# A change to a kernel

A Trainium2 kernel in raw Bass. Each change is traced through the code before it is run; then its result is given, and at the end why.

## The inputs

From the reference program:

~~~python
D_MODEL = 1024
BATCH = 1
SEQ = 256
DEPTH = 1
HEAD_DIM = 64
GRID_W = 64
NA_HEADS = 8
NA_WIN_ROWS = 8
NA_WIN_COLS = 16
NA_QCOL_BLOCK = 16
NA_KCOL_BLOCK = NA_QCOL_BLOCK + NA_WIN_COLS
DIL_CONFIGS = ((128, 1), (512, 4), (2048, 16))
DIL_HEADS_PER_GROUP = 4
DIL_N_GROUPS = len(DIL_CONFIGS)
DIL_QBLOCK = 64
ROT_DIM = HEAD_DIM // 4
ROPE_THETA = 500000.0
NA_WIDTH = NA_HEADS * HEAD_DIM
DIL_WIDTH = DIL_N_GROUPS * DIL_HEADS_PER_GROUP * HEAD_DIM
DIL_OUT_WIDTH = DIL_HEADS_PER_GROUP * HEAD_DIM
IN_WIDTH = 3 * NA_WIDTH + 3 * DIL_WIDTH + 2 * D_MODEL
PEER_HEADS = 8
PEER_NKEYS = 128
PEER_NEXPERTS = PEER_NKEYS * PEER_NKEYS
PEER_QDIM = 256
PEER_TOPK = 16
PEER_CHUNK = 256
PLE_DIM = 256
RMS_EPS = 1e-6
CHUNK = 64
Q_BLOCK = 128
MIX_WIDTH = D_MODEL
POOL_WIDTH = MIX_WIDTH // 2
POOL_WINDOWS = (2, 4, 8, 16)
POOL_GROUPS = len(POOL_WINDOWS)
POOL_GROUP_DIM = POOL_WIDTH // POOL_GROUPS
ATTN_WIDTH = MIX_WIDTH - POOL_WIDTH
DIFF_HEAD_DIM = 64
D_FF = 2816
EPS = 1e-6
def setup_inputs(seed=0):
    out = dict(first_inputs(seed))
    for name, value in second_inputs(seed + 1).items():
        if name != "x":
            out[name + "_2"] = value
    return out
def setup_inputs(seed=0):
    import zlib
    import numpy as np
    out = dict(_drawn_inputs(seed))
    spreads = {}
    factors = {'qk_norm_na': 3.072,
     'qk_norm_dil': 3.832,
     'norm_ple': 5.058,
     'lambda_q1_2': 2.919,
     'conv_b_2': 5.147,
     'pool_scale_2': 2.752,
     'attn_norm_g_2': 3.005,
     'norm_ffn_g_2': 3.534}
    for name, (base, spread) in spreads.items():
        noise = np.random.default_rng([zlib.crc32(name.encode()), seed]).standard_normal(out[name].shape)
        drawn = base * np.exp(spread * noise) if base else spread * noise
        out[name] = jnp.asarray(drawn.astype(out[name].dtype))
    for name, factor in factors.items():
        out[name] = (out[name] * factor).astype(out[name].dtype)
    return out
~~~

## The kernel

This version passes the check below. Parts that the changes do not touch are left out, as marked.

~~~python
import math
from contextlib import ExitStack
import numpy as np
import concourse.bass as bass
from concourse import mybir
T = 256
# ... lines 7 to 12 stand in the diff
LISTED = 28
BESIDE = 76
# ... lines 15 to 17 left out
for _n, _w in (("nmix", 8), ("nffn", 8), ("nple", 8), ("nmix2", 8), ("nffn2", 8), ("nfin", 8),
# ... lines 19 to 21 left out
    COLS[_n] = (_at, _w)
    _at += _w
# ... lines 24 to 30 stand in the diff
C1 = {}
_at = 0
for _n, _w in (("mna", 64), ("cosd", 256), ("sind", 256), ("mg0", 512), ("mg1", 256), ("mg2", 256)):
    C1[_n] = (_at, _w)
    _at += _w
# ... lines 36 to 38 left out
for _n, _w in (("mdf", 384), ("mean", 1536)):
    C2[_n] = (_at, _w)
    _at += _w
# ... lines 42 to 46 left out
for _n, _k, _m in DENSE:
# ... lines 48 to 58 left out
def low_on_dve(n):
# ... lines 60 to 63 left out
    if AFTER <= n < SLOT0["wo2"] + 2 * NE:
        return n in (AFTER + 5, *(SLOT0["w_in2"] + 2 * NE + i for i in (1, 2, 3)))
    return n % 2 == 1 and n >= AFTER
def peer_steps():
    u = 0
    while u < ROUTED:
        if u == ROUTED - 2:
# ... lines 71 to 79 stand in the diff
    while u < NE:
        if u >= NE - 4:
# ... lines 82 to 85 left out
    for j in range(NE):
        while ahead < min(j + 4, NE):
            yield "a", ahead
            ahead += 1
# ... lines 90 to 95 stand in the diff
                ("qs", 7), ("va", 1), ("stat", 0), ("va", 2), ("ft", 0), ("va", 3), ("fk", 0))
    for n in range(12):
# ... lines 98 to 131 left out
def gates_before(u):
    n = 0
    for what, i in peer_steps():
        if what == "g":
            n += 1
        elif what == "u" and i == u:
            return n
def slots_before(m):
    n = 0
    for what, i in peer_steps():
# ... lines 142 to 145 left out
class Count:
# ... lines 147 to 153 left out
    def up(self, name, *keys, by=1):
        self.n[name] = self.n.get(name, 0) + by
        for k in keys:
            self.value[k] = (name, self.n[name])
        return self.sem(name), by
    def at(self, *key):
        if self.dry and key not in self.value:
            return None, 0
        name, n = self.value[key]
        return self.sem(name), n
    def again(self):
        self.dry, self.n = False, {}
class Dry:
    def then_inc(self, *a):
        return self
    def op(self, *a, **k):
# ... lines 170 to 176 stand in the diff
    def wait_ge(self, sem, v):
        if v > 0 and self.seen.get(id(sem), 0) < v:
            self.seen[id(sem)] = v
            self.e.wait_ge(sem, v)
def build(nc, A):
    f32 = mybir.dt.float32
    u32 = mybir.dt.uint32
# ... lines 184 to 192 left out
    with ctx:
        K = Count(lambda name: ctx.enter_context(nc.semaphore(name)))
        up, at, place = K.up, K.at, K.place
        class Arena:
            def __init__(self):
                self.ctx = ExitStack()
            def take(self, name, w, dt=f32):
                return self.ctx.enter_context(nc.sbuf_tensor(name, [128, w], dt))[:, :]
            def close(self):
                self.ctx.close()
# ... lines 203 to 212 left out
        RS = top_.take("RS", 256)
        ar = Arena()
        HFt = ar.take("HF", 2048)
        ar.close()
        ar = Arena()
        oh = [ar.take(f"oh{i}", 1024).rearrange("p (b j n) -> p b j n", b=2, j=4) for i in range(2)]
        ar.close()
        asp = [top_.take(f"asp{i}", 512, f32r) for i in range(4)]
        PS = ctx.enter_context(nc.psum_tensor("PS", [128, 4096], f32))
        XT = XTt.rearrange("p (c t) -> p c t", c=8)
        HF = HFt.rearrange("p (c t) -> p c t", c=8)
        HS = HSt.rearrange("p (s c t) -> p s c t", s=2, c=8)
        ar = Arena()
# ... lines 226 to 231 left out
        ar = Arena()
# ... lines 233 to 254 left out
        ar.close()
        ar = Arena()
        mrg = ar.take("mrg", 4096, f32r).rearrange("p (s c t) -> p s c t", s=2, c=8)
        ar.close()
# ... lines 259 to 269 stand in the diff
        Ssc = ar.take("Ssc", 4096).rearrange("p (a c n) -> p a c n", a=2, c=16)
        top = ar.take("top", 512).rearrange("p (a c n) -> p a c n", a=2, c=16)
        ixu = ar.take("ixu", 512).bitcast(u32).rearrange("p (a c n) -> p a c n", a=2, c=16)
# ... lines 273 to 275 left out
        posu = ar.take("posu", 256).bitcast(u32).rearrange("p (a h n) -> p a h n", a=2, h=8)
        abu = ar.take("abu", 1024).bitcast(u32).rearrange("p (b a h n) -> p b a h n", b=4, a=2, h=8)
# ... lines 278 to 280 left out
        sel = ar.take("sel", 768).rearrange("p (b a n) -> p b a n", b=3, a=2)
        ssum = ar.take("ssum", 32).rearrange("p (b a h) -> p b a h", b=2, a=2)
        ar.close()
        ar = Arena()
# ... lines 285 to 290 left out
        posf = ar.take("posf", 256)
        ang = ar.take("ang", 256)
# ... lines 293 to 299 stand in the diff
        v2 = ar.take("v2", 1024).rearrange("p (a n) -> p a n", a=2)
        mixT = ar.take("mixT", 4096, f32r).rearrange("p (s c t) -> p s c t", s=2, c=8)
# ... lines 302 to 308 left out
        rs2 = ar.take("rs2", 40).rearrange("p (b a n) -> p b a n", b=5, a=2)
        rT = ar.take("rT", 2)
# ... lines 311 to 317 stand in the diff
        ex.close()
        ar = Arena()
        actT = ar.take("actT", 44 * 256, f32r).rearrange("p (s c t) -> p s c t", s=2, c=22)
        ub = [ar.take(f"ub{i}", 512) for i in range(3)]
        ar.close()
        def bank(i, w=512):
            return PS[:, 512 * i:512 * i + w]
        def psum(*key):
            return bank(place.get(key, 0))
        def col(name, i=0, w=1):
            return CL[:, COLS[name][0] + i:COLS[name][0] + i + w]
        def con(name):
            if name in COLS:
                return col(name, 0, COLS[name][1])
            return CC[:, C0[name][0]:C0[name][0] + C0[name][1]]
        def raw(n):
            return RAW[:, (n % NRAW) * 1024:(n % NRAW + 1) * 1024]
        def spl(n):
            at_ = (n % NSPL) * 2048
            return SPL[:, at_:at_ + 1024], SPL[:, at_ + 1024:at_ + 2048]
        ident = con("ident")
# ... lines 339 to 350 left out
        def bias_of(h, a):
            at_ = 384 * h + 128 * (1 - a)
# ... lines 353 to 363 left out
        PLAIN = 22
# ... lines 365 to 431 left out
        def pe_program(e):
            w = Once(e)
            used, turn, cur = {7: None}, {}, [0, 0]
            def take(ring, *key):
                banks = RINGS[ring]
                i = turn.get(ring, 0)
                turn[ring] = i + 1
                b = banks[i % len(banks)]
                if b in used:
                    w.wait_ge(*at("ev", *used[b]))
                used[b], place[key] = key, b
                return bank(b)
            def mm(out, l, r, start=True, stop=True, skip=False):
                return e.matmul(out, l, r, start=start, stop=stop, skip_group_check=skip)
            def mm3(out, l, r, start, stop, skip=False):
                mm(out, l[0], r[0], start, False, skip)
                mm(out, l[0], r[1], False, False, skip)
                return mm(out, l[1], r[0], False, stop, skip)
            def slot(d=0):
                w.wait_ge(*at("lo", cur[0] + d))
                hi, lo = spl(cur[0] + d)
# ... lines 453 to 469 left out
            def linear(tag, nch, kch, rhs, key, ring="lin", half=False, n0=0, pair=False, mid={}):
                hi = lo = ps = None
# ... lines 472 to 477 left out
                for n in range(n0, nch):
# ... lines 479 to 481 left out
                    for kk in range(kch):
                        b = cur[1] % 8
                        if b == 0:
                            hi, lo = slot()
# ... lines 486 to 497 left out
            def rhs_h(kk):
                return HS[:, 0, kk, :], HS[:, 1, kk, :]
# ... lines 500 to 519 left out
            def nat(tag, ring, X, key, j):
# ... lines 521 to 524 left out
                hi, lo = slot()
# ... lines 526 to 562 left out
            for what, i in first_steps():
# ... lines 564 to 580 left out
                elif what == "ft":
                    lo, n = ((8, 8), (28, 12))[i]
# ... lines 583 to 662 left out
            for n in range(17):
# ... lines 664 to 666 left out
                if n % 4 == 0 and n:
                    for a in range(2):
                        ps = take("scr", "sc", n // 4 - 1, a)
                        w.wait_ge(*at("keys"))
                        for j in range(4):
                            c = 4 * (n // 4 - 1) + j
                            w.wait_ge(*at("ev", "q", c))
                            t = mm(ps[:, j * 128:j * 128 + 128], qp[:, c, a * 128:a * 128 + 128], keysT[:, c % 2, :])
                        t.then_inc(*up("pe_key", ("full", "sc", n // 4 - 1, a)))
            acc_open = False
            for what, i in peer_steps():
                if what == "u":
                    hi, lo = slot()
# ... lines 680 to 688 stand in the diff
                        w.wait_ge(*at("selected"))
                        for b in range(3):
                            t = e.transpose(ps[:, b * 128:b * 128 + 128], sel[:, b, a, :], ident)
# ... lines 692 to 698 stand in the diff
                elif what == "v":
                    parts_v = [slot()]
# ... lines 701 to 705 left out
                    w.wait_ge(*at("apart", i))
                    if i == NE - 2:
                        last_v = parts_v
                        cur[0] += 1
                        continue
# ... lines 711 to 721 stand in the diff
                                           *[("used", cur[0]), ("used", cur[0] - 1), ("v", i)] * (c == 7)))
                    if i < NE - 1:
# ... lines 724 to 730 left out
            def mean(g):
# ... lines 732 to 737 left out
                mm(ps[:, 128:256], pN[:, 1, c:c + 128], m[:, 256:384], False, True).then_inc(
                    *up("pe_pool", ("full", "mean", g)))
            def pool_map(g):
# ... lines 741 to 743 left out
                mm(ps[:, 0:256], poolw[:, g, :], dT[:, g, :]).then_inc(*up("pe_pool", ("full", "pl", g)))
            for what, i in second_steps():
# ... lines 746 to 757 left out
                elif what == "rp":
                    ps = take("scr3", "rp", i)
                    w.wait_ge(*at("raw2", i))
                    mm(ps[:, 0:256], con("permr"), qk2[:, i, :]).then_inc(*up("pe_rotate", ("full", "rp", i)))
# ... lines 762 to 814 left out
            first = linear("up", PLAIN, 8, rhs_x(4), x_of(4), "fb", True, pair=True)
# ... lines 816 to 833 left out
        def act_program(e):
# ... lines 835 to 907 left out
            for what, i in first_steps():
# ... lines 909 to 923 left out
                elif what == "stat":
                    lo, hi = ((0, 16), (16, 40))[i]
# ... lines 926 to 969 left out
                elif what == "gn":
                    ps = psum("gn", i)[:, 0:256]
                    w.wait_ge(*at("gnraw", i))
                    e.activation(ps, ps, ACT.Sigmoid).then_inc(*up("act_copy", ("sgn", i)))
                    step()
                    w.wait_ge(*at("mixed", i))
                    e.activation(mrg[:, 0, i, :], ps, ACT.Copy).then_inc(*up("act_high", ("mhi", i)))
                    if i == 7:
                        warm(ACT.Sqrt)
            def square_x(j):
                def f(n):
                    if n == 0 and j > 1:
                        warm(ACT.Sqrt)
                    if j < 5:
                        if n == 0:
                            w.wait_ge(*at(*(("ev", "bdl", 7) if j == 1 else ("ev", "nat", 3, 1))))
                        if n < 7:
                            ps = psum("out" if j == 1 else "wo", n)[:, 0:256]
                            w.wait_ge(*at("xnew", j, n))
                            e.activation(HX[j][:, 0, n, :], ps, ACT.Copy, scale=col(GAINS[j], n)).then_inc(
                                *up("act_norm", ("xhi", j, n)))
                            e.activation(XT[:, n, :], ps, ACT.Copy).then_inc(*up("act_x", ("xt", j, n)))
                            e.activation(HF[:, n, :], ps, ACT.Square).then_inc(*up("act_square", ("sq", j, n)))
                            return
                        gained(j, n)
                    square(j, n)
                    if j == 5:
                        e.activation(fin[:, n, :], XT[:, n, :], ACT.Copy, scale=col("nfin", n)).then_inc(
                            *up("act_norm", ("fin", n)))
# ... lines 999 to 1008 left out
            for n in range(17):
                next(gq, None)
                if n % 4 == 0 and n:
                    for a in range(2):
                        c4 = n // 4 - 1
                        w.wait_ge(*at("full", "sc", c4, a))
# ... lines 1015 to 1038 stand in the diff
                        for k, dst in enumerate((sinr, cosr)):
                            w.wait_ge(*at("angle", k))
                            e.activation(dst, dst, ACT.Sin).then_inc(*up("act_sin", ("sin", k)))
                elif what == "g":
                    n = slots_before(i)
                    w.wait_ge(*at("full", "g", i))
                    w.wait_ge(*at("ev", "t3", 1))
# ... lines 1046 to 1051 stand in the diff
            split(AFTER + 1)
            split(AFTER + 2)
# ... lines 1054 to 1063 left out
            def pgate(n):
                if n < 8:
                    w.wait_ge(*at("pgs", n))
                    e.activation(pg[:, n, :], pg[:, n, :], ACT.Sigmoid).then_inc(*up("act_copy", ("sig", n)))
# ... lines 1068 to 1076 left out
            def raw2(n):
                w.wait_ge(*at("full", "qk2", n))
                e.activation(qk2[:, n, :], psum("qk2", n)[:, 0:256], ACT.Copy).then_inc(*up("act_copy", ("raw2", n)))
            def by_token2(pair):
                by_token("nat", pair, (v2 if pair < 2 else pN)[:, :, (pair % 2) * 256:(pair % 2) * 256 + 256], rT, "ev", "rT")
            def mean(g):
                w.wait_ge(*at("full", "mean", g))
                e.activation(dT[:, g, :], psum("mean", g)[:, 0:256], ACT.Copy).then_inc(*up("act_copy", ("ev", "mean", g)))
            def pool_high(g):
                w.wait_ge(*at("full", "pl", g))
                e.activation(mixT[:, 0, g, :], psum("pl", g)[:, 0:256], ACT.Copy, scale=col("psc", g)).then_inc(
                    *up("act_high", ("plhi", g)))
            def head_high(h):
                w.wait_ge(*at("headed", h))
                e.activation(mixT[:, 0, 4 + h, :], psum("rs2", h)[:, 0:256], ACT.Copy).then_inc(*up("act_high", ("mixhi", h)))
            segs = ((0, 128), (128, 384))
            for what, i in second_steps():
# ... lines 1094 to 1106 left out
                elif what == "exp":
# ... lines 1108 to 1110 left out
                    for k, (lo, hi) in enumerate(segs):
                        for n in range(2):
                            t = e.activation(sv[:, n, lo:hi], sv[:, n, lo:hi], ACT.Exp,
                                             bias=b[:, 2 * k + n:2 * k + n + 1],
                                             accum_out=b[:, 4 + 2 * k + n:5 + 2 * k + n])
# ... lines 1116 to 1180 left out
        def dve_program(e):
            w = Once(e)
            cur = [0, 0]
            def split(n):
                if n < NSLOT and low_on_dve(n):
                    hi, lo = spl(n)
                    w.wait_ge(*at("hi", n))
                    e.tensor_tensor(lo, raw(n), hi.bitcast(f32), ALU.subtract).then_inc(*up("dve_low", ("lo", n)))
            def low_of(hi, lo, x, *keys):
                return e.tensor_tensor(lo, x, hi.bitcast(f32), ALU.subtract).then_inc(*up("dve_part", *keys))
            def parts(hi, lo, x, *keys):
                e.tensor_copy(hi, x).then_inc(*up("dve_part", ("phi", *keys[0])))
                w.wait_ge(*at("phi", *keys[0]))
                return low_of(hi, lo, x, *keys)
# ... lines 1195 to 1263 left out
            for what, i in first_steps():
# ... lines 1265 to 1284 left out
                elif what == "stat":
                    lo, mid, hi = ((0, 8, 16), (16, 28, 40))[i]
# ... lines 1287 to 1391 left out
                def f(n):
                    ps = psum(tag, n)[:, 0:256]
                    w.wait_ge(*at("full", tag, n))
                    if n < 7:
                        e.tensor_tensor(ps, ps, XT[:, n, :], ALU.add).then_inc(*up("dve_x", ("xnew", j, n)))
                    else:
                        e.tensor_tensor(XT[:, n, :], XT[:, n, :], ps, ALU.add).then_inc(
                            *up("dve_x", ("xt", j, n), ("ev", tag, n)))
                    if n:
                        low_part(n - 1)
                        if n == 7:
                            gained(j, 7)
                        sum_up(j, n - 1)
                    if n == 7:
                        sum_up(j, 7)
# ... lines 1407 to 1441 left out
            def look_up(a):
                for b in range(2):
                    ab = abf[:, b, a].unsqueeze(3).to_broadcast([128, 8, 16, 16])
# ... lines 1445 to 1448 left out
                    e.tensor_tensor(eqs[b], ab, io, ALU.is_equal).then_inc(*up("dve_pick", ("eq", a, b)))
# ... lines 1450 to 1461 left out
            def route():
# ... lines 1463 to 1468 left out
                e.tensor_copy(ixf, ixu).then_inc(*up("dve_pick", ("ixf",)))
                for a in range(2):
# ... lines 1471 to 1473 left out
                    e.tensor_tensor(cv, tv[:, :, 0, 0:4].unsqueeze(3).to_broadcast([128, 8, 4, 16]),
                                    tv[:, :, 1, :].unsqueeze(2).to_broadcast([128, 8, 4, 16]),
                                    ALU.add).then_inc(*up("dve_pick", ("cand0", a)))
                    cv = cand[:, a, :, 64:112].rearrange("p h (i j) -> p h i j", i=12)
                    e.tensor_tensor(cv, tv[:, :, 0, 4:16].unsqueeze(3).to_broadcast([128, 8, 12, 4]),
                                    tv[:, :, 1, 0:4].unsqueeze(2).to_broadcast([128, 8, 12, 4]),
                                    ALU.add).then_inc(*up("dve_pick", ("cand", a)))
# ... lines 1481 to 1488 left out
                for a in range(2):
                    e.tensor_tensor(g_[:, a], scv[:, a], scv[:, a, :, 0:1].to_broadcast([128, 8, 16]),
                                    ALU.subtract).then_inc(*up("dve_pick", ("shifted",)))
                for i, (n_, op_) in enumerate(((4, ALU.logical_shift_right), (15, ALU.bitwise_and),
                                               (2, ALU.logical_shift_right), (3, ALU.bitwise_and))):
                    e.tensor_scalar(abu[:, i], posu, n_, None, op_).then_inc(*up("dve_pick", ("bits",)))
                yield
                w.wait_ge(*at("bits"))
                e.tensor_copy(abf, abu).then_inc(*up("dve_pick", ("abf",)))
                w.wait_ge(*at("abf"))
                e.tensor_scalar(far, abf[:, 0], 4.0, None, ALU.is_ge).then_inc(*up("dve_pick", ("far",)))
                e.tensor_tensor(abf[:, 2:4], abf[:, 2:4], abf[:, 0:2], ALU.subtract).then_inc(*up("dve_pick", ("ab1",)))
                w.wait_ge(*at("ab1"))
                for b in range(2):
                    e.tensor_tensor(abf[:, 2 + b], abf[:, 2 + b], far, ALU.mult).then_inc(*up("dve_pick", ("ab2",)))
                yield
                w.wait_ge(*at("ab2"))
                e.tensor_tensor(abf[:, 0:2], abf[:, 0:2], abf[:, 2:4], ALU.add).then_inc(*up("dve_pick", ("ab3",)))
                w.wait_ge(*at("ab3"))
                e.scalar_tensor_tensor(abf[:, 0], far, -12.0, abf[:, 0], ALU.mult,
                                       ALU.add).then_inc(*up("dve_pick", ("ab",)))
# ... lines 1510 to 1514 left out
                for a in range(2):
                    e.tensor_reduce(ssum[:, 0, a], g_[:, a], AX, ALU.add).then_inc(*up("dve_pick", ("gsum",)))
                w.wait_ge(*at("gsum"))
                e.reciprocal(ssum[:, 1], ssum[:, 0]).then_inc(*up("dve_pick", ("grec",)))
                w.wait_ge(*at("grec"))
                for a in range(2):
                    e.tensor_tensor(g_[:, a], g_[:, a], ssum[:, 1, a].unsqueeze(2).to_broadcast([128, 8, 16]),
                                    ALU.mult).then_inc(*up("dve_pick", ("selected",)))
# ... lines 1523 to 1534 stand in the diff
                w.wait_ge(*at("stored", m))
                e.tensor_tensor(GB[:, 0:n, 4 * m:4 * m + 4], GB[:, 0:n, 4 * m:4 * m + 4],
                                psum("g", m).rearrange("p (t i) -> p i t", t=4)[:, 0:n, :],
                                ALU.mult).then_inc(*up("dve_gated", ("gated4", m), ("ev", "g", m)))
            def angles():
                two_pi = 2.0 * math.pi
                p1 = 6.28125
                p2 = math.floor((two_pi - p1) * 2.0 ** 18) / 2.0 ** 18
                p3 = two_pi - p1 - p2
                magic = 12582912.0
                pi_ = 3.1415925
                w.wait_ge(*at("pos"))
                e.tensor_copy(posf, posi).then_inc(*up("dve_angle", ("posf",)))
                yield
                w.wait_ge(*at("posf"))
                e.tensor_scalar(ang, posf, con("invf"), None, ALU.mult).then_inc(*up("dve_angle", ("ang",)))
                yield
                w.wait_ge(*at("ang"))
                for k, (dst, quarter) in enumerate(((sinr, 0.0), (cosr, 0.25))):
                    e.tensor_scalar(kq, ang, 1.0 / two_pi, quarter, ALU.mult, ALU.add).then_inc(*up("dve_angle", ("kq0", k)))
                    yield
                    w.wait_ge(*at("kq0", k))
                    e.tensor_scalar(kq, kq, magic, None, ALU.add).then_inc(*up("dve_angle", ("kq1", k)))
                    yield
                    w.wait_ge(*at("kq1", k))
                    e.tensor_scalar(kq, kq, magic, None, ALU.subtract).then_inc(*up("dve_angle", ("kq2", k)))
                    yield
                    w.wait_ge(*at("kq2", k))
                    e.scalar_tensor_tensor(dst, kq, -p1, ang, ALU.mult, ALU.add).then_inc(*up("dve_angle", ("kq3", k)))
                    yield
                    w.wait_ge(*at("kq3", k))
                    e.scalar_tensor_tensor(dst, kq, -p2, dst, ALU.mult, ALU.add).then_inc(*up("dve_angle", ("kq4", k)))
                    yield
                    w.wait_ge(*at("kq4", k))
                    e.scalar_tensor_tensor(dst, kq, -p3, dst, ALU.mult, ALU.add).then_inc(*up("dve_angle", ("kq5", k)))
                    yield
                    w.wait_ge(*at("kq5", k))
                    if quarter:
                        e.tensor_scalar(dst, dst, math.pi / 2, None, ALU.add).then_inc(*up("dve_angle", ("kq6", k)))
                        yield
# ... lines 1575 to 1592 stand in the diff
                    split(cur[0] + NSPL)
                    cur[0] += 1
                    if i >= LISTED - NSPL and (i - LISTED + NSPL) % 3 != 1:
                        next(routing, None)
                    t = 4 * gates_before(i)
                    if t:
                        w.wait_ge(*at("gelu", i))
                        w.wait_ge(*at("stored", t // 4 - 1))
                        e.tensor_tensor(GB[:, i, 0:t], GB[:, i, 0:t], psum("u", i)[:, 0:t],
                                        ALU.mult).then_inc(*up("dve_gated", ("ev", "u", i)))
                elif what == "v":
# ... lines 1604 to 1624 stand in the diff
            def expert_sum(c):
                w.wait_ge(*at("vsum", c))
                e.tensor_tensor(XT[:, 2 * c:2 * c + 2, :], XT[:, 2 * c:2 * c + 2, :],
                                bank((0, 1, 4, 7)[c]).rearrange("p (j t) -> p j t", j=2), ALU.add).then_inc(
# ... lines 1629 to 1649 left out
            def pg_add(n):
                if n < 8:
                    w.wait_ge(*at("full", "pg", n))
                    e.tensor_tensor(pg[:, n, :], psum("pg", n)[:, 0:256], RS, ALU.mult).then_inc(
                        *up("dve_x", ("pgs", n), ("ev", "pg", n)))
                if n:
# ... lines 1656 to 1661 left out
                    e.tensor_tensor(XT[:, c, :], XT[:, c, :], pl, ALU.add).then_inc(
# ... lines 1663 to 1760 left out
            for f in range(22):
# ... lines 1762 to 1779 left out
                for j in range(2):
                    c = f + 22 * j
                    e.scalar_tensor_tensor(uv[:, j, 1:256], pv[:, j, 0:255], col("cw1", c), uv[:, j, 1:256], ALU.mult,
                                           ALU.add).then_inc(*up("dve_conv", ("conv1", f, j)))
                    w.wait_ge(*at("conv1", f, j))
                    e.scalar_tensor_tensor(uv[:, j, 2:256], pv[:, j, 0:254], col("cw0", c), uv[:, j, 2:256], ALU.mult,
                                           ALU.add).then_inc(*up("dve_conv", ("conv", f, j), *[("ev", "up", f)] * j))
# ... lines 1787 to 1793 left out
            for c in range(0, 8, 2):
                w.wait_ge(*at("fin", c + 1))
                w.wait_ge(*at("full", "end"))
                e.tensor_tensor(HF[:, c:c + 2, :], fin[:, c:c + 2, :],
                                psum("end")[:, 0:256].unsqueeze(1).to_broadcast([128, 2, 256]), ALU.mult).then_inc(
                    *up("dve_norm", ("hn", 5, c + 1)))
        def pool_program(e):
            w = Once(e)
            cur = [0, 0]
            def split(n):
                if n < NSLOT and not low_on_dve(n):
                    hi, lo = spl(n)
                    w.wait_ge(*at("hi", n))
                    e.tensor_tensor(lo, raw(n), hi.bitcast(f32), ALU.subtract).then_inc(*up("pool_low", ("lo", n)))
            for n in range(NSPL):
                split(n)
            def biased(h):
# ... lines 1811 to 1813 left out
                e.tensor_tensor(b, b, c1v["mna"].unsqueeze(1).to_broadcast([128, 6, 64]), ALU.add).then_inc(
# ... lines 1815 to 1827 left out
            for what, i in peer_steps():
# ... lines 1829 to 1834 stand in the diff
            run(walk(cur, 8, 8, split, nothing, pair=True))
            def up_normed(n):
                f = n // 2
                if f < 8:
                    w.wait_ge(*at("rstd", 4))
                    e.tensor_tensor(HF[:, f, :], XT[:, f, :], RS, ALU.mult).then_inc(*up("pool_norm", ("xr", f)))
                    w.wait_ge(*at("xr", f))
                    e.tensor_scalar(HF[:, f, :], HF[:, f, :], col(GAINS[4], f), None, ALU.mult).then_inc(
                        *up("pool_norm", ("hn", 4, f)))
                if 2 <= f < 10:
                    w.wait_ge(*at("hhi", 4, f - 2))
                    e.tensor_tensor(HS[:, 1, f - 2, :], HF[:, f - 2, :], HS[:, 0, f - 2, :].bitcast(f32),
# ... lines 1847 to 1870 left out
def _blocks(w, order=None, wide=()):
# ... lines 1872 to 1875 left out
    if wide:
        b = b.copy()
        for c in wide:
            pair = b[c:c + 2].transpose(1, 0, 2, 3).reshape(2, k // 128, 128, 128).copy()
            b[c:c + 2] = pair
    b = b.reshape(-1, 8, 128, 128).transpose(0, 2, 1, 3)
    return b.reshape(-1, 128, 1024)
def _cols(v):
    return np.asarray(v, np.float32).reshape(-1, 128).T
def _constants():
    c0 = np.zeros((128, NC0), np.float32)
    def put(c, at, name, v):
        a, w = at[name]
# ... lines 1889 to 1894 stand in the diff
    for b in (0, 64):
# ... lines 1896 to 1901 left out
    put(c0, C0, "permd", m)
    put(c0, C0, "permr", r)
    c1 = np.zeros((128, NC1), np.float32)
    kcol = np.arange(64)
# ... lines 1906 to 1936 left out
    return c0, c1, c2
def _layout(i):
    f = lambda n: np.asarray(i[n])
    x = f("x")[0]
    out = {"xT": x.T.reshape(8, 128, 256).transpose(1, 0, 2).reshape(128, 2048)}
    up = f("w_up_2")[0]
    o = [j for k in range(22) for j in (k, k + 22)]
    out["dense"] = np.concatenate([
        _blocks(f("w_in")[0], [0, 4, 1, 5, 2, 6, 3, 7, *range(8, 30)], (8, 10, 24, 26, 28)), _blocks(f("w_branch_na")[0]),
        _blocks(f("w_in")[0], range(38, 46)), _blocks(f("w_branch_dil")[0]), _blocks(f("w_in")[0], range(30, 38)),
        _blocks(f("w_out")[0]), _blocks(f("peer_w_query")[0]), _blocks(f("w_ple")[0]),
# ... lines 1948 to 1953 stand in the diff
    def put(name, v):
        a, w = COLS[name]
        cols[0:v.shape[0], a:a + w] = v
    for name, key in (("nmix", "norm_mix"), ("nffn", "norm_ffn"), ("nple", "norm_ple"),
                      ("nmix2", "norm_mix_g_2"), ("nffn2", "norm_ffn_g_2"), ("nfin", "norm_final_g_2")):
        put(name, _cols(f(key)))
    for name, key, j in (("qna", "qk_norm_na", 0), ("kna", "qk_norm_na", 1), ("qdil", "qk_norm_dil", 0),
                         ("kdil", "qk_norm_dil", 1)):
        put(name, np.tile(f(key)[0, j], 2)[:, None])
    put("psc", _cols(f("pool_scale_2")))
    put("ang", f("attn_norm_g_2")[0].T)
# ... lines 1965 to 1986 left out
def program(nc, arrays):
    A = {k: nc.dram_tensor(f"in_{k}", v.shape, mybir.dt.from_np(v.dtype), kind="ExternalInput").ap()
         for k, v in arrays.items()}
    A["out"] = nc.dram_tensor("out_y", (128, 2048), mybir.dt.float32, kind="ExternalOutput").ap()
# ... lines 1991 to 2000 left out
~~~

## The check

Each version is built for the chip and then run in the instruction-level simulator with its race detector on. The run must end, and the outputs must be finite and agree with the reference within bounds. A version can fail by a data race, a semaphore race, a deadlock, NaN or inf, wrong values, a read of memory that it has not written, or a refusal by the build. The simulator fills memory that was never written with NaN and refuses most reads of bytes that still belong to an earlier tile.

## Change 1, to the kernel above

~~~diff
--- before.py
+++ after.py
@@ -7,6 +7,9 @@
 NEG = -1.0e30
 ROT_D = 16
 NE = 128
+TG = 32
+W = T - TG
+GROUPS = 128 // TG
 NRAW = 4
 NSPL = 3
 ROUTED = 48
@@ -24,7 +27,7 @@
 NCOL = _at
 C0 = {}
 _at = 0
-for _n, _w in (("ident", 128), ("iota", 128), ("permd", 128), ("permr", 128)):
+for _n, _w in (("ident", 128), ("iota", 128), ("permd", 128), ("permr", 128), ("fold", TG)):
     C0[_n] = (_at, _w)
     _at += _w
 NC0 = _at
@@ -71,9 +74,9 @@
             yield "turn", 0
         yield "u", u
         u += 1
-    for m in range(T // 4):
+    for m in range(W // 4):
         yield "g", m
-        while (u - ROUTED) * (T // 4) < (m + 1) * BESIDE:
+        while (u - ROUTED) * (W // 4) < (m + 1) * BESIDE:
             yield "u", u
             u += 1
     ahead = 0
@@ -90,6 +93,8 @@
         if j == NE // 2:
             yield "late", 0
         yield "v", j
+def gather_slots():
+    return {j * 107 // (TG - 1): j for j in range(TG)}
 def first_steps():
     yield from (("pair", 0), ("lin", 2), ("qs", 0), ("qs", 1), ("lin", 3), ("qs", 2), ("lin", 4), ("qs", 3),
                 ("lin", 5), ("qs", 4), ("lin", 6), ("tot", 0), ("qs", 5), ("lin", 7), ("qs", 6), ("va", 0), ("turn", 0),
@@ -170,7 +175,7 @@
         return self
     wait_ge = matmul = transpose = activation = tensor_tensor = tensor_scalar = op
     scalar_tensor_tensor = tensor_copy = tensor_reduce = reciprocal = memset = dma_start = op
-    max = max_index = match_replace = op
+    max = max_index = match_replace = indirect_dma_start = op
 class Once:
     def __init__(self, e):
         self.e, self.seen = e, {}
@@ -259,11 +264,17 @@
         ao.close()
         ex = Arena()
         T3f = ex.take("T3f", 768).rearrange("p (b t) -> p b t", b=3)
+        rows = ex.take("rows", 2048)
+        xrow, yrow = rows[:, 0:1024], rows[:, 1024:2048]
+        copies = yrow.rearrange("p (c m) -> p c m", c=8)
+        urow = ex.take("urow", 1024)
+        vrow = ex.take("vrow", 1024)
+        hrow, grow, erow = RS[:, 0:TG], RS[:, TG:2 * TG], RS[:, 2 * TG:3 * TG].bitcast(u32)
         ar = Arena()
-        GB = ar.take("GB", NE * 256).rearrange("p (i t) -> p i t", t=256)
+        GB = ar.take("GB", NE * W).rearrange("p (i t) -> p i t", t=W)
         ar.close()
         ar = Arena()
-        ar.take("first", 58 * 256)
+        ar.take("before", ROUTED * W)
         keysT = ar.take("keysT", 256).rearrange("p (a n) -> p a n", a=2)
         qpc = ar.take("qpc", 4096)
         qp = qpc.rearrange("p (c t) -> p c t", c=16)
@@ -293,7 +304,7 @@
         kq = ar.take("kq", 256)
         cosr = ar.take("cosr", 256)
         sinr = ar.take("sinr", 256)
-        LATE = 22
+        LATE = 25
         pg = ar.take("pg", 2048).rearrange("p (c t) -> p c t", c=8)
         pN = ar.take("pN", 1024).rearrange("p (a n) -> p a n", a=2)
         qk2 = ar.take("qk2", 2048).rearrange("p (c t) -> p c t", c=8)
@@ -311,7 +322,7 @@
         rsF = ar.take("rsF", 4)
         ar.take("gap2", 44)
         HXb = ar.take("HXb", 4096, f32r).rearrange("p (s c t) -> p s c t", s=2, c=8)
-        fin = ar.take("fin", 2048).rearrange("p (c t) -> p c t", c=8)
+        fin = rows.rearrange("p (c t) -> p c t", c=8)
         mdf = c2[:, 0:384]
         HX = (HS, HXa, HS, HXb, HXb)
         ar.close()
@@ -680,9 +691,15 @@
                     ps = take("u", "u", i)
                     for c in range(8):
                         w.wait_ge(*at("hlo", 1, c))
-                        t = mm3(ps[:, 0:256], (hi[:, c, :], lo[:, c, :]), rhs_h(c), c == 0, c == 7)
+                        t = mm3(ps[:, 0:W], (hi[:, c, :], lo[:, c, :]), (HS[:, 0, c, 0:W], HS[:, 1, c, 0:W]), c == 0, c == 7)
                     t.then_inc(*up("pe_expert", ("used", cur[0]), ("full", "u", i)))
                     cur[0] += 1
+                    if i in (8, 9):
+                        ps = take("scr", "xrow", i - 8)
+                        for c in range(4):
+                            w.wait_ge(*at("copies"))
+                            t = mm(ps[:, c * 128:c * 128 + 128], copies[:, 4 * (i - 8) + c, :], ident)
+                        t.then_inc(*up("pe_turn", ("full", "xrow", i - 8)))
                 elif what == "turn":
                     for a in range(2):
                         ps = take("scr", "t3", a)
@@ -692,7 +709,7 @@
                         t.then_inc(*up("pe_turn", ("full", "t3", a)))
                 elif what == "g":
                     ps = take("g", "g", i)
-                    w.wait_ge(*at("marks", i))
+                    w.wait_ge(*at("weighed", i))
                     for j in range(4):
                         t = mm(ps[:, j * 128:j * 128 + 128], oh[i % 2][:, 0, j, :], oh[i % 2][:, 1, j, :])
                     t.then_inc(*up("pe_gate", ("full", "g", i)))
@@ -711,11 +728,15 @@
                     vs = [i]
                     if i == NE - 1:
                         vs, parts_v = [i - 1, i], last_v + parts_v
+                        w.wait_ge(*at("yrow", TG - 1))
+                        for c in range(8):
+                            o = bank((0, 1, 4, 7)[c // 2])[:, (c % 2) * 256 + W:(c % 2) * 256 + 256]
+                            mm(o, yrow[:, c * 128:c * 128 + 128], con("fold"), False, False, True)
                     for c in range(8):
                         for v, (hi, lo) in zip(vs, parts_v):
                             s = asp[v % 4]
-                            t = mm3(bank((0, 1, 4, 7)[c // 2])[:, (c % 2) * 256:(c % 2) * 256 + 256],
-                                    (hi[:, c, :], lo[:, c, :]), (s[:, 0:256], s[:, 256:512]),
+                            t = mm3(bank((0, 1, 4, 7)[c // 2])[:, (c % 2) * 256:(c % 2) * 256 + W],
+                                    (hi[:, c, :], lo[:, c, :]), (s[:, 0:W], s[:, 256:256 + W]),
                                     v == 0 and c % 2 == 0, v == NE - 1 and c % 2 == 1, True)
                         if i == NE - 1 and c % 2 == 1:
                             t.then_inc(*up("pe_expert", ("vsum", c // 2),
@@ -1015,24 +1036,57 @@
                         e.activation(Ssc[:, a, 4 * c4:4 * c4 + 4, :],
                                      psum("sc", c4, a).rearrange("p (c n) -> p c n", c=4),
                                      ACT.Copy).then_inc(*up("act_copy", ("ev", "sc", c4, a)))
+            def weighed(m):
+                w.wait_ge(*at("marks", m))
+                w.wait_ge(*at("ev", "t3", 1))
+                for j in range(4):
+                    q = e.activation(oh[m % 2][:, 1, j, :], oh[m % 2][:, 1, j, :], ACT.Copy,
+                                     scale=T3f[:, 2, 4 * m + j:4 * m + j + 1])
+                q.then_inc(*up("act_weigh", ("weighed", m)))
+            beside = gather_slots()
             for what, i in peer_steps():
                 if what == "u":
                     split(cur[0] + NSPL)
                     cur[0] += 1
                     w.wait_ge(*at("full", "u", i))
-                    ps, t = psum("u", i)[:, 0:256], 4 * gates_before(i)
-                    if t < T:
-                        e.activation(GB[:, i, t:T], ps[:, t:T],
+                    ps, t = psum("u", i)[:, 0:W], 4 * gates_before(i)
+                    if t < W:
+                        e.activation(GB[:, i, t:W], ps[:, t:W],
                                      ACT.Gelu).then_inc(*up("act_gelu", ("gelu", i), *[("ev", "u", i)] * (t == 0)))
                     if t:
                         e.activation(ps[:, 0:t], ps[:, 0:t], ACT.Gelu).then_inc(*up("act_gelu", ("gelu", i)))
                     if i == ROUTED - 12:
                         w.wait_ge(*at("shifted"))
                         e.activation(sel[:, 2], sel[:, 2], ACT.Exp).then_inc(*up("act_exp", ("expg",)))
+                    if i == 6:
+                        w.wait_ge(*at("hn", 1, 7))
+                        e.activation(copies.rearrange("p c (g t) -> p c g t", g=GROUPS),
+                                     HF[:, :, W:T].unsqueeze(2).to_broadcast([128, 8, GROUPS, TG]),
+                                     ACT.Copy).then_inc(*up("act_copy", ("copies",)))
+                    if i in (9, 10):
+                        w.wait_ge(*at("full", "xrow", i - 9))
+                        e.activation(xrow[:, 512 * (i - 9):512 * (i - 9) + 512], psum("xrow", i - 9),
+                                     ACT.Copy).then_inc(*up("act_copy", ("ev", "xrow", i - 9)))
+                    if i == ROUTED - 1:
+                        weighed(0)
+                        weighed(1)
+                elif what == "a":
+                    w.wait_ge(*at("gated4", W // 4 - 1))
+                    w.wait_ge(*at("ev", "u", i))
+                    if i >= 4:
+                        w.wait_ge(*at("v", i - 4))
+                    e.activation(asp[i % 4][:, 0:W], GB[:, i, :], ACT.Copy).then_inc(*up("act_part", ("ahi", i)))
                 elif what == "v":
                     if i < NE - 2:
                         split(cur[0] + NSPL)
                     cur[0] += 1
+                    if i - 1 in beside:
+                        j = beside[i - 1]
+                        w.wait_ge(*at("dot", j))
+                        e.activation(hrow[:, j:j + 1], hrow[:, j:j + 1], ACT.Gelu).then_inc(*up("act_row", ("hgelu", j)))
+                        w.wait_ge(*at("hgelu", j))
+                        e.activation(hrow[:, j:j + 1], hrow[:, j:j + 1], ACT.Copy,
+                                     scale=grow[:, j:j + 1]).then_inc(*up("act_row", ("hrow", j)))
                     if i == NE - 8:
                         warm(ACT.Sqrt)
                     if i == NE - 16:
@@ -1046,6 +1100,8 @@
                     e.activation(GB[:, n:NE, 4 * i:4 * i + 4],
                                  psum("g", i).rearrange("p (t i) -> p i t", t=4)[:, n:NE, :],
                                  ACT.Copy).then_inc(*up("act_gates", ("stored", i)))
+                    if i < W // 4 - 2:
+                        weighed(i + 2)
             w.wait_ge(*at("used", EXPERT + NE - 1))
             for c in range(4):
                 gained(2, c)
@@ -1523,12 +1579,16 @@
             def marks(m):
                 if m >= 2:
                     w.wait_ge(*at("full", "g", m - 2))
-                for j in range(4):
-                    t = 4 * m + j
-                    e.tensor_scalar(oh[m % 2][:, 0, j, :], con("iota"), T3f[:, 0, t:t + 1], None, ALU.is_equal)
-                    q = e.tensor_scalar(oh[m % 2][:, 1, j, :], con("iota"), T3f[:, 1, t:t + 1], T3f[:, 2, t:t + 1],
-                                        ALU.is_equal, ALU.mult)
-                q.then_inc(*up("dve_mark", ("marks", m)))
+                e.tensor_tensor(oh[m % 2], con("iota").unsqueeze(1).unsqueeze(1).to_broadcast([128, 2, 4, 128]),
+                                T3f[:, 0:2, 4 * m:4 * m + 4].unsqueeze(3).to_broadcast([128, 2, 4, 128]),
+                                ALU.is_equal).then_inc(*up("dve_mark", ("marks", m)))
+            def chosen():
+                for g in range(GROUPS):
+                    c = slice(TG * g, TG * g + TG)
+                    r = slice(TG * g, TG * g + TG)
+                    e.scalar_tensor_tensor(erow[r, 0:TG], sel[128 - TG:128, 1, 1, c], 128.0, sel[128 - TG:128, 0, 1, c],
+                                           ALU.mult, ALU.add).then_inc(*up("dve_pick", ("erow",)))
+                    e.tensor_copy(grow[r, :], sel[128 - TG:128, 2, 1, c]).then_inc(*up("dve_pick", ("grow",)))
             def gated(m):
                 n = slots_before(m)
                 w.wait_ge(*at("gelu", n - 1))
@@ -1575,18 +1635,21 @@
                         w.wait_ge(*at("kq6", k))
                     e.tensor_scalar(dst, dst, pi_, -pi_, ALU.min, ALU.max).then_inc(*up("dve_angle", ("angle", k)))
                     yield
-            routing, turning = route(), angles()
+            routing, turning, beside = route(), angles(), gather_slots()
             for _ in range(4):
                 next(routing)
             for what, i in peer_steps():
                 if what == "turn":
                     run(routing)
+                    w.wait_ge(*at("selected"))
+                    chosen()
                     for a in range(2):
                         w.wait_ge(*at("full", "t3", a))
                         e.tensor_copy(T3f[:, :, a * 128:a * 128 + 128],
                                       psum("t3", a)[:, 0:384].rearrange("p (b t) -> p b t", b=3)).then_inc(
                             *up("dve_turn", ("ev", "t3", a)))
                     w.wait_ge(*at("ev", "t3", 1))
+                    w.wait_ge(*at("full", "xrow", 1))
                     marks(0)
                     marks(1)
                 elif what == "u":
@@ -1604,21 +1667,34 @@
                     if i < NE - 2:
                         split(cur[0] + NSPL)
                     cur[0] += 1
+                    if i in beside:
+                        j = beside[i]
+                        w.wait_ge(*at("urow", j))
+                        w.wait_ge(*at("ev", "xrow", 1))
+                        e.scalar_tensor_tensor(urow, urow, 1.0, xrow, ALU.mult, ALU.mult,
+                                               accum_out=hrow[:, j:j + 1]).then_inc(*up("dve_row", ("dot", j)))
+                    if i - 2 in beside:
+                        j = beside[i - 2]
+                        w.wait_ge(*at("vrow", j))
+                        w.wait_ge(*at("hrow", j))
+                        if j == 0:
+                            t = e.tensor_scalar(yrow, vrow, hrow[:, 0:1], None, ALU.mult)
+                        else:
+                            w.wait_ge(*at("yrow", j - 1))
+                            t = e.scalar_tensor_tensor(yrow, vrow, hrow[:, j:j + 1], yrow, ALU.mult, ALU.add)
+                        t.then_inc(*up("dve_row", ("yrow", j)))
                     if i >= NE // 2:
                         next(turning, None)
                 elif what == "g":
-                    if i < T // 4 - 2:
+                    if i < W // 4 - 2:
                         marks(i + 2)
                     if i:
                         gated(i - 1)
-                    if i == T // 4 - 1:
+                    if i == W // 4 - 1:
                         gated(i)
                 elif what == "a":
-                    w.wait_ge(*at("gated4", T // 4 - 1))
-                    w.wait_ge(*at("ev", "u", i))
-                    if i >= 4:
-                        w.wait_ge(*at("v", i - 4))
-                    parts(asp[i % 4][:, 0:256], asp[i % 4][:, 256:512], GB[:, i, :], ("apart", i))
+                    w.wait_ge(*at("ahi", i))
+                    low_of(asp[i % 4][:, 0:W], asp[i % 4][:, 256:256 + W], GB[:, i, :], ("apart", i))
                 elif what == "late":
                     w.wait_ge(*at("p"))
                     parts(PLr[:, 0:512], PLr[:, 512:1024], pF, ("psplit",))
@@ -1829,6 +1905,17 @@
                 if what in "uv":
                     split(cur[0] + NSPL)
                     cur[0] += 1
+                if what == "turn":
+                    w.wait_ge(*at("erow"))
+                    for j in range(TG):
+                        at_ = bass.IndirectOffsetOnAxis(ap=erow[:, j:j + 1], axis=0)
+                        if j:
+                            w.wait_ge(*at("dot", j - 1))
+                        e.indirect_dma_start(urow, None, A["er"], at_).then_inc(*up("urow", ("urow", j), by=16))
+                        if j:
+                            w.wait_ge(*at("yrow", j - 1))
+                        e.indirect_dma_start(vrow, None, A["ev"].rearrange("a b c -> (a b) c"), at_).then_inc(
+                            *up("vrow", ("vrow", j), by=16))
             run(walk(cur, 8, 2, split, nothing))
             run(walk(cur, 8, 8, split, nothing, pair=True))
             run(walk(cur, 16, 8, split, nothing, pair=True))
@@ -1889,6 +1976,7 @@
         c[:, a:a + w] = v
     p = np.arange(128)
     put(c0, C0, "ident", np.eye(128))
+    put(c0, C0, "fold", p[:, None] % TG == np.arange(TG)[None, :])
     put(c0, C0, "iota", np.arange(128)[None, :])
     m = np.zeros((128, 128), np.float32)
     r = np.zeros((128, 128), np.float32)
@@ -1948,6 +2036,7 @@
         _blocks(f("w_ple_gate")[0]), _blocks(f("w_in_2")[0], [4, 8, 5, 9, 6, 10, 7, 11, *range(12, 16), *range(4)], (8, 10, 12, 14)), _blocks(f("w_o_2")[0]), _blocks(up, o),
         _blocks(f("w_down_2")[0])])
     out["eu"] = f("peer_expert_u")[0].reshape(128, 128, 8, 128).transpose(1, 3, 2, 0).reshape(128, 128, 1024)
+    out["er"] = f("peer_expert_u")[0].reshape(128, 128, 1024).transpose(1, 0, 2).reshape(128 * 128, 1024)
     out["ev"] = f("peer_expert_v")[0].reshape(128, 128, 1024).transpose(1, 0, 2)
     out["keysT"] = f("peer_sub_keys")[0].transpose(2, 0, 1).reshape(128, 256)
     cols = np.zeros((128, NCOL), np.float32)
~~~

### Trace

1. The hunks in order.
 - Constants: TG=32, W=224, GROUPS=4; C0 gains "fold".
 - `peer_steps` runs g over W//4 = 56 steps. `gather_slots` maps step j*107//31 to j.
 - `Dry` learns `indirect_dma_start`.
 - SBUF: `ex` gains rows, urow, vrow (4096 words). GB narrows to 224 columns, "first" becomes "before", LATE goes 22 to 25, `fin` becomes a view of rows. hrow, grow, erow are views of RS.
 - PE: u and v use 224 columns; new xrow, weighed wait, fold matmul.
 - ACT: weighed, copies, xrow, "a" high part, Gelu rows.
 - DVE: one-op marks, `chosen`, dot, yrow, low part of "a".
 - Pool: at "turn", 32 pairs of gathers.
 - Host: fold, "er".

2. Addresses, in words from the base of `ex`. Before, keysT stood at 768 + 58*256 = 15616; now it stands at 768 + 4096 + 48*224 = 15616. GB ended at 768 + 32768 = 33536; now it ends at 4864 + 28672 = 33536. The routing scratch keeps its place, and GB slots 0 to 47 end where it starts. Slot 48 is first written by ACT in step g 0, whose `w.wait_ge(*at("ev", "t3", 1))` follows DVE's routing and `chosen`. No clash arises there.

3. Are the expert indices right? "eu" puts the second key index on the slot and the first on the output partition. `erow` = sel[1]*128 + sel[0], and "er" and "ev" are both transposed to second*128 + first. Row 32g+t, column j names choice 32g+j of token 224+t, so 128 x 32 covers 32 tokens x 128 choices. Both inputs of that op start at partition 96, one quadrant, so the hazard in the Trainium skill's VectorE page (two SBUF inputs in different quadrants) does not apply. The output dtype is u32, and values up to 16383 are exact in fp32.

4. RS as home of hrow, grow and erow: `chosen` runs after "selected", hence after routing on normalised x. RS is next needed at the norm after the expert sums, and PE holds those behind `at("yrow", TG - 1)`. That ordering closes the overlap.

5. The fold matmul writes columns 224 to 255 of each half bank with start False. The v==0, even-c matmul has start True, and by the skill's PSUM page it clears the whole bank's bits, data untouched. Columns 224 to 255 are thus clear and get overwritten; the dense matmuls stay in 0 to 223. `expert_sum` reads 512 written columns.

6. copies and xrow: ACT writes copies at u 6 after `hn 1 7`; PE turns them at u 8 and 9; ACT stores xrow at u 9 and 10. yrow shares bytes with copies, and its first write comes after `at("ev", "xrow", 1)` on DVE. Closed. marks/weighed: oh is reused only after full g m-2, and the multiply moved to ACT, which PE waits for. Consistent.

7. The gathers on Pool. DVE and ACT place their share of gather j at v steps from `beside`: dot j at v j*107//31, hrow one step later, yrow two steps later. Pool places all 32 under `if what == "turn":`, before u 46. Does its queue get through?
 - j=0: waits erow, then issues urow 0 and vrow 0. No further wait.
 - j=1: `if j: w.wait_ge(*at("dot", j - 1))` waits for dot 0. DVE issues dot 0 only at step v 0, since gather_slots()[0] is 0.
 - j=31: waits for dot 30, at v 103, and yrow 30, at v 105.
 So Pool's in-order stream stands from "turn" until v 0 at the least, and is freed fully only after v 105.

8. What does Pool owe meanwhile? Its loop is `if what in "uv": split(cur[0] + NSPL)`, and its split makes the low part of every slot with `not low_on_dve(n)`. At "turn" Pool has passed u 0 to u 45, so its low parts reach the slot of u 48 (45 + 3). The slot of u 49 is split only in its u 46 iteration, after the gather loop.

9. Who splits the slot of u 49? `low_on_dve` ends `return n % 2 == 1 and n >= AFTER`. ACT calls `split(AFTER + 1)` right after the peer loop, so AFTER lies past the expert slots. For an expert slot the printed return is False, which assigns it to Pool. Lines 60 to 63 are left out and might hand some expert slots to DVE; the diff does not touch them. To rescue this order they would have to give DVE every slot from u 49 up to and past v 0, and most of the v slots, leaving Pool idle there. The printed lines do not show that.

10. Following it on. PE at u 49 calls `slot()`, which does `w.wait_ge(*at("lo", cur[0] + d))`. That low part is behind Pool's wait on dot 0. dot 0 is in DVE's v 0 step, behind u 49 to u 127: DVE waits there on `gelu`, which ACT makes only after `full u i` from PE. The cycle is PE u 49 -> Pool split -> dot 0 -> DVE v 0 -> gelu -> PE u 49. If only some of these slots are Pool's, the cycle closes at the first such slot; each one before v 105 closes it in the same way through a later dot or yrow.

11. Is the wait perhaps a DMA-side one? No: the Trainium skill's DMA page says DMA engines do not wait on semaphores and the wait sits on the issuing sequencer. Pool's later tensor_tensor cannot pass it.

12. Remaining place: `fin` as a view of rows. rows is at words 768 to 2815 of `ex`. After `ex.close()`, actT starts at the same base with 11264 words, so fin[n] covers actT high chunk 3+n. w_down goes through `_blocks` output-major, so fin[0] can be written after down chunk 0 while PE still reads actT for chunks 1 to 7. No printed wait separates them; the schedule of those lines is left out. This is a possible data race near the end of the run, well after step 10.

13. Weighing. The Pool stall comes first and, on the printed return of `low_on_dve`, holds on every schedule, since it is a cycle of waits and not a matter of timing. The fin/actT overlap would only be met if the run got that far. Index, fold and layout arithmetic all held up. The forecast is a deadlock during the expert u steps, with the race on fin as the second candidate.

Verdict before the run: it deadlocks (chance of passing: 9 in 100).

### Result

The version failed with a data race.

~~~text
RaceCondition: Single-core race (core 0)
WRITE(rows) without proper synchronization with prior op READ(actT) which is PE instruction #10504, but this WRITE is only synchronized with PE instructions through #10492.
Prior Instruction I-11597 :  PE Matmult out=[dt.float32@PS_set+512:[[4096, 128], [1, 256]]] in=[dt.float32r@actT_set+768:[[11264, 128], [1, 256]], dt.float32r@SPL_set+5248:[[6144, 128], [1, 128]]] start_tensor_calc=False stop_tensor_calc=False tile_size=(128, 128) tile_position=(0, 0) 
Current Instruction I-14906 : ACT Activation out=[dt.float32@rows_set:[[2048, 128], [1, 256]]] in=[dt.float32@XT_set:[[2048, 128], [1, 256]], 0, dt.float32@CL_set+40:[[246, 128], [1, 1]], 0] func=ActivationFunctionType.Copy  update:S[s_act_norm]++1
~~~

## Trying a fix

Step 12 found it: ACT's `fin[0]` write covers words 0 to 255 of `rows`, words 768 to 1023 of `actT`, which PE #10504 still reads; the sync reaches #10492. A repair needs f32 storage dead throughout the down projection: HXb's address, likely clear of `actT` on the left-out takes.

~~~diff
--- before.py
+++ after.py
@@ -322,6 +322,8 @@
         rsF = ar.take("rsF", 4)
         ar.take("gap2", 44)
+        fin_ = Arena()
+        fin = fin_.take("fin", 2048).rearrange("p (c t) -> p c t", c=8)
+        fin_.close()
         HXb = ar.take("HXb", 4096, f32r).rearrange("p (s c t) -> p s c t", s=2, c=8)
-        fin = rows.rearrange("p (c t) -> p c t", c=8)
         mdf = c2[:, 0:384]
         HX = (HS, HXa, HS, HXb, HXb)
~~~

`fin` takes and frees 2048 f32 words just before HXb takes 4096 at the same address, as HF, oh and asp already share bytes, so the space total stays. HXb feeds the up projection, and every down result follows those reads in PE order, so the chain behind the `fin` write should cover them. A left-out later use of HXb, or wrong values that the race hid, remain the smaller risks. Chance of passing: 85 in 100.

The patched version passed the check.

The run confirms that words for `fin` outside `rows` end the race; the patched version was not run on a chip. The patch cures the overlap, adds no wait, and gives up only the sharing with `rows`. The printed takes before HXb already pass word 16000 from the base of `ex`, beyond the 11264 words of `actT`. That HXb's last readers come before the down products is a guess at left-out lines; the passing check bears it out.

## Why change 1 failed

The rule comes from the message and the code: a write must be ordered after the earlier reads of its bytes, not only after the producer of its input. Before the change, `fin = ar.take("fin", 2048)` had words of its own after HXb. A chip could be harmed: later outputs could multiply overwritten activations.

The trace in hindsight. Step 9 went wrong. It took `return n % 2 == 1 and n >= AFTER` as assigning the expert slots to Pool, though it noted unprinted branches ahead of it. Steps 8 and 10 fell with it: step 8 had the slot of u 49 split by Pool's u 46 iteration, and step 10 put that low part behind Pool's wait on dot 0. Step 13 then said that the cycle "holds on every schedule". The run reached the final norm, so no such cycle stood, and the patched version passes with the gather loop untouched. The printed DVE loop calls `split(cur[0] + NSPL)` in its u and v steps, and its routing condition `i >= LISTED - NSPL` changes the pace exactly where the slot of u LISTED is split. Both hint that DVE takes expert slots, and neither was weighed. They are no proof: the branches of `low_on_dve` that decide it are left out.

Step 12 had the true fault, with the right chunk arithmetic, but ranked it as merely possible. `for n in range(n0, nch)` around `for kk in range(kch)` shows that later outputs read every chunk again; the down call is not printed, but the instruction numbers in the message fit this nest.

To carry over. When a change re-homes a late buffer as a view of an earlier arena's tile, list what reuses those words after that arena closes, and check that the new writer is ordered after their last use, directly or through a chain of waits, and not only after its own input's producer.
